# A change to a kernel

A Trainium2 kernel in raw Bass. Each change is traced through the code before it is run; then its result is given, and at the end why.

## The inputs

From the reference program:

~~~python
D_MODEL = 1024
BATCH = 1
SEQ = 256
DEPTH = 2
HEAD_DIM = 64
FOX_HEADS = 4
SB_HEADS = 4
MLA_HEADS = 4
MLA_Q_RANK = 256
MLA_KV_RANK = 128
MLA_NOPE_DIM = 64
MLA_ROPE_DIM = 32
MLA_V_DIM = 128
ROPE_THETA = 10000.0
BLOCK_Q = 128
FOX_W = FOX_HEADS * HEAD_DIM
SB_W = SB_HEADS * HEAD_DIM
MLA_W = MLA_HEADS * MLA_V_DIM
MIX_W = FOX_W + SB_W + MLA_W
IN_SPLITS = (FOX_W, FOX_W, FOX_W, FOX_HEADS, SB_W, SB_W, SB_W, MLA_Q_RANK, MLA_KV_RANK, MLA_ROPE_DIM)
IN_W = sum(IN_SPLITS)
PEER_HEADS = 8
PEER_NKEYS = 128
PEER_EXPERTS = PEER_NKEYS * PEER_NKEYS
PEER_QDIM = 128
PEER_TOPK = 16
TOKEN_CHUNK = 128
PLE_DIM = 256
EPS = 1e-6
kernel_name = "hymba_fox_stickbreak_mla_peer_trunk"
_drawn_inputs = setup_inputs
def setup_inputs(seed: int = 0) -> dict:
    key = jax.random.key(seed)
    ks = jax.random.split(key, 24)
    f32 = jnp.float32
    def normal(k, shape, scale):
        return jax.random.normal(k, shape, f32) * scale
    def gain(k, shape):
        return 1.0 + 0.02 * jax.random.normal(k, shape, f32)
    return {
        "x": normal(ks[0], (BATCH, SEQ, D_MODEL), 1.0),
        "p": normal(ks[1], (DEPTH, BATCH, SEQ, PLE_DIM), 1.0),
        "positions": jnp.broadcast_to(jnp.arange(SEQ, dtype=jnp.int32), (BATCH, SEQ)),
        "norm_mix_g": gain(ks[2], (DEPTH, D_MODEL)),
        "w_in": normal(ks[3], (DEPTH, D_MODEL, IN_W), D_MODEL ** -0.5),
        "b_forget": jax.random.uniform(ks[4], (DEPTH, FOX_HEADS), f32, 1.0, 5.0),
        "mla_q_norm_g": gain(ks[5], (DEPTH, MLA_Q_RANK)),
        "w_uq": normal(ks[6], (DEPTH, MLA_Q_RANK, MLA_HEADS * (MLA_NOPE_DIM + MLA_ROPE_DIM)), MLA_Q_RANK ** -0.5),
        "mla_kv_norm_g": gain(ks[7], (DEPTH, MLA_KV_RANK)),
        "w_ukv": normal(ks[8], (DEPTH, MLA_KV_RANK, MLA_HEADS * (MLA_NOPE_DIM + MLA_V_DIM)), MLA_KV_RANK ** -0.5),
        "mix_out_norm_g": gain(ks[9], (DEPTH, MIX_W)),
        "w_o": normal(ks[10], (DEPTH, MIX_W, D_MODEL), MIX_W ** -0.5),
        "norm_ffn_g": gain(ks[11], (DEPTH, D_MODEL)),
        "peer_w_query": normal(ks[12], (DEPTH, D_MODEL, PEER_HEADS * PEER_QDIM), D_MODEL ** -0.5),
        "peer_sub_keys": normal(ks[13], (DEPTH, PEER_HEADS, 2, PEER_NKEYS, PEER_QDIM // 2), (PEER_QDIM // 2) ** -0.5),
        "peer_u": normal(ks[14], (DEPTH, PEER_EXPERTS, D_MODEL), D_MODEL ** -0.5),
        "peer_v": normal(ks[15], (DEPTH, PEER_EXPERTS, D_MODEL), PEER_HEADS ** -0.5),
        "w_ple": normal(ks[16], (DEPTH, PLE_DIM, D_MODEL), PLE_DIM ** -0.5),
        "ple_norm_g": gain(ks[17], (DEPTH, D_MODEL)),
        "w_ple_gate": normal(ks[18], (DEPTH, D_MODEL, D_MODEL), D_MODEL ** -0.5),
        "final_norm_g": gain(ks[19], (D_MODEL,)),
    }
def setup_inputs(seed=0):
    import zlib
    import numpy as np
    out = dict(_drawn_inputs(seed))
    spreads = {}
    factors = {'mla_q_norm_g': 2.987, 'ple_norm_g': 24.427, 'final_norm_g': 8.086}
    for name, (base, spread) in spreads.items():
        noise = np.random.default_rng([zlib.crc32(name.encode()), seed]).standard_normal(out[name].shape)
        drawn = base * np.exp(spread * noise) if base else spread * noise
        out[name] = __import__('jax').numpy.asarray(drawn.astype(out[name].dtype))
    for name, factor in factors.items():
        out[name] = (out[name] * factor).astype(out[name].dtype)
    return out
~~~

## The kernel

This version passes the check below. Parts that the changes do not touch are left out, as marked.

~~~python
from contextlib import ExitStack
import numpy as np
import concourse.bass as bass
from concourse import mybir
ALU = mybir.AluOpType
ACT = mybir.ActivationFunctionType
AX_X = mybir.AxisListType.X
F32 = mybir.dt.float32
I32 = mybir.dt.int32
U32 = mybir.dt.uint32
P = 128
D = 1024
KT = D // P
SEQ, TILES, DEPTH = 256, 2, 2
STEPS = DEPTH * TILES
HEADS, HD = 4, 64
NOPE, ROPE, VD = 64, 32, 128
QK = NOPE + ROPE
QR, KVR = 256, 128
# ... lines 20 to 26 left out
WRING, WSLOT = 3, 2048
# ... lines 28 to 39 left out
C_ID, C_LE, C_GT, C_STRICT, C_LATER, C_BLOCK, C_FREQ, C_IOTA, C_ONE = 0, 128, 256, 384, 512, 640, 704, 720, 736
C_W = 737
HALF_P, HALF_D = P // 2, D // 2
TILES_PE = [(0, 0), (1, 1), (1, 0), (0, 1)]
G_MIX, G_Q, G_KV, G_OUT, G_PLE, G_FFN, G_W = 0, 8, 10, 11, 19, 27, 35
# ... lines 45 to 132 left out
        turn = Shares(stream, w)
# ... lines 134 to 158 left out
def trunk(nc, x, p_t, pos, gains, forget_b, ffn_g, final_g, w_in, w_latent, w_out, w_query, keys,
          rows, w_ple, w_gate, consts, out):
    with ExitStack() as ctx:
        def sb(name, shape, dt=F32):
            return ctx.enter_context(nc.sbuf_tensor(name, shape, dt))
        def sem(name):
            return ctx.enter_context(nc.semaphore(name))
        ring = sb("ring", [P, RING, 2 * D])
        wring = sb("wring", [P, WRING, WSLOT])
        h = sb("h", [P, TILES, D])
        hT = sb("hT", [P, KT, P])
        y = sb("y", [P, D])
        xc = sb("xc", [P, 2, D])
        wa = sb("wa", [P, 2048])
        wb = sb("wb", [P, 2048])
        cst = sb("cst", [P, C_W])
        gn = sb("gn", [P, DEPTH, G_W])
        fb = sb("fb", [P, DEPTH, HEADS])
# ... lines 177 to 179 left out
        lifts = sb("lifts", [P, TILES, D])
# ... lines 181 to 198 left out
        inv = sb("inv", [P, 4, 3])
        top_v = sb("top_v", [P, 2 * PH, TOPK])
        top_i = sb("top_i", [P, 2 * PH, TOPK], U32)
        best_v = sb("best_v", [P, PH, TOPK])
        gsum = sb("gsum", [P, 2, PH])
# ... lines 204 to 209 stand in the diff
        diag = sb("diag", [P, RING, HALF_P])
        acc = ctx.enter_context(nc.psum_tensor("acc", [P, 2, 512], F32))
        bank = [ctx.enter_context(nc.psum_tensor(f"bank{i}", [P, 512], F32)) for i in range(6)]
        ident = cst[:, C_ID:C_ID + P]
        tri_le = cst[:, C_LE:C_LE + P]
        tri_gt = cst[:, C_GT:C_GT + P]
        ones = cst[:, C_ONE:C_ONE + 1].broadcast_to([P, P])
        strict = cst[:, C_STRICT:C_STRICT + P]
        not_later = cst[:, C_LATER:C_LATER + P]
        iota = cst[:, C_IOTA:C_IOTA + TOPK]
        block_id = cst[:, C_BLOCK:C_BLOCK + HALF_P]
# ... lines 221 to 223 left out
        logb = wb[:, 0:1024].rearrange("p (t c) -> p t c", t=2)
        lom = wb[:, 1024:2048].rearrange("p (t c) -> p t c", t=2)
        mla_s = wb[:, 1024:2048].rearrange("p (h k) -> p h k", h=HEADS)
        gate_s = wb[:, 0:1024]
        qTs = wb[:, 256:768].rearrange("p (g two c) -> p g two c", g=2, two=2)
        qTf = wb[:].rearrange("p (g x) -> p g x", g=2)[:, :, 768:1024].rearrange("p g (two c) -> p g two c", two=2)
        query_room = wb[:, 256:1024], wb[:, 1792:2048]
        gain_blocks = wa[:, 0:1024].rearrange("p (k c) -> p k c", k=KT)
        final_gain = held[:, 2, 0:D]
        lat = wa[:, 512:512 + QR + KVR]
        latT = wa[:, 0:3 * P].rearrange("p (k c) -> p k c", k=3)
        rot = wb[:, 0:(HEADS + 1) * ROPE].rearrange("p (h c) -> p h c", h=HEADS + 1)
        rot_p = wa[:, 1024:1024 + 4 * (HEADS + 1) * HALF].rearrange("p (i h c) -> p i h c", i=4, h=HEADS + 1)
# ... lines 237 to 242 stand in the diff
        part_f, part_id = (y[:, i * 256:(i + 1) * 256].rearrange("p (h two k) -> p h two k", two=2, h=PH) for i in range(2))
        part_i = part_f.bitcast(U32)
        best_f, spare_f = (y[:, 256 + i * 128:256 + (i + 1) * 128].rearrange("p (h k) -> p h k", h=PH) for i in range(2))
        best_i = best_f.bitcast(U32)
        pT = tuple(lifts[:, 1, i * 512:(i + 1) * 512].rearrange("p (a s) -> p a s", a=2) for i in range(DEPTH))
        kTf = (kTf0[:], lifts[:, 0, 0:256].rearrange("p (g c) -> p g c", g=2))
        kTs = (kTs0[:], lifts[:, 0, 256:512].rearrange("p (g c) -> p g c", g=2))
# ... lines 250 to 258 left out
        sig_tail = wb[:, 0:1024].rearrange("p (r n) -> p r n", r=2)
        turned_tail = ((bank[0][:, 0:256], bank[0][:, 256:512]), (bank[1][:, 0:256], acc[:, 0, 0:256]))
        gate_parts = (bank[3], acc[:, 1, :])
# ... lines 262 to 276 left out
        def score(hp, s):
            hd, half = divmod(hp, 2)
            b, col = divmod(hd, 4)
            if s == 0:
# ... lines 281 to 287 stand in the diff
        held_keys_in = sem("held_keys_in")
        first_gain_in = sem("first_gain_in")
        final_gain_in = sem("final_gain_in")
        gain_blocks_ready = sem("gain_blocks_ready")
# ... lines 292 to 312 left out
        zeroed = sem("zeroed")
        angles_ready = sem("angles_ready")
        trig_ready = sem("trig_ready")
        normed = sem("normed")
# ... lines 317 to 320 left out
        cum_copied = sem("cum_copied")
        slab_in = [sem(f"slab_in{k}") for k in range(KT)]
        slab_used = sem("slab_used")
# ... lines 324 to 329 stand in the diff
        logf_ready = sem("logf_ready")
        cum_ready = sem("cum_ready")
        latent_turned = sem("latent_turned")
# ... lines 333 to 389 left out
        def front_banks(s):
            return [acc[:, 0, :], acc[:, 1, :], bank[4][:, :], bank[5][:, :]] if s == 1 else [b[:, :] for b in bank[2:6]]
        def waiter(eng):
            seen = {}
            def next_of(s, n=1):
                seen[s.name] = seen.get(s.name, 0) + n
                eng.wait_ge(s, seen[s.name])
            return next_of
        @block.sync
        def _(sp):
# ... lines 400 to 408 stand in the diff
                load(ring[:, k, 0:IN_W], w_in[0, k * P:(k + 1) * P, :], slab_in[k])
                if k == 1:
                    load(h[:, 1, :], x[P:2 * P, :], x_in[1])
# ... lines 412 to 422 left out
            def load_out(l):
                for k in range(OUT_HELD, KT // 2):
                    load(slab(KT // 2 + k - OUT_HELD), source["out"](l, k), held_in[KT // 2 + k - OUT_HELD])
            def load_p(l):
                load(pT[l], p_t[l * 2 * P:(l + 1) * 2 * P, :].rearrange("(a p) s -> p a s", p=P), pT_in[l])
            for n, (kind, k, s) in enumerate(order):
# ... lines 429 to 431 left out
                if n == 0:
                    load(held_latent[:], source["latent"](0, 0), held_latent_in)
                if n == WRING:
                    for i in range(KT // 2):
                        load(slab(i), source["query"](0, i), held_in[i])
                    load(held_keys[:], source["keys"](0, 0), held_keys_in)
# ... lines 438 to 440 left out
                if (kind, k, s) == ("in", 6, TILES):
                    sp.wait_ge(latent_done, TILES)
                    load(held_latent[:], source["latent"](1, 0), held_latent_in)
                if (kind, k, s) == ("in", 4, TILES):
                    load_out(1)
                if (kind, k, s) == ("out", 0, TILES):
                    for i in range(KT // 2):
                        load(slab(i), source["query"](1, i), held_in[i])
                    load(held_keys[:], source["keys"](1, 0), held_keys_in)
                if (kind, k, s) == ("gate", 2, STEPS - 2):
                    sp.wait_ge(query_ready, len(CHUNKS[0]) + 2 * (STEPS - 1))
                    load_p(1)
                    load(slab(0), source["ple"](l, 0), held_in[0])
                    load(slab(1), source["gate"](l, KEPT), held_in[1])
                src = source[kind](l, k)
                if len(src.shape) == 3:
                    dst = wring[:, n % WRING, :].rearrange("p (a n) -> p a n", a=2)
                else:
                    dst = wring[:, n % WRING, 0:src.shape[1]]
                sp.dma_start(dst, src).then_inc(weight_in[n % WRING], 16)
                if n == WRING - 1:
                    load_out(0)
                    load(xc[:, 0, :], ffn_g[0].partition_broadcast(P), first_gain_in)
            sp.wait_ge(ids_ready, chunks_until(STEPS - 1))
            sp.wait_ge(row_used, (STEPS - 1) * PAIRS + 1)
            load(final_gain, final_g.partition_broadcast(P), final_gain_in)
            for c in range(2):
                load(gain_tail[rows_of(c), :], final_g[cols_of(c)].partition_broadcast(HALF_P), gain_tail_in)
# ... lines 469 to 476 left out
        def _(pool):
# ... lines 478 to 495 left out
        def _(pe):
# ... lines 497 to 505 left out
            def experts(step, k):
# ... lines 507 to 509 left out
                if step == STEPS - 1 and k >= WHOLE:
                    r = (k - WHOLE) // TAIL
                    for c in range(2):
                        last = pe.matmul(acc[rows_of(c), r, :], diag[:, j, :], ring[:, j, D:][:, cols_of(c)],
# ... lines 514 to 516 left out
                for r, c in TILES_PE:
                    last = pe.matmul(acc[rows_of(c), r, :], diag[rows_of(r), j, :], ring[rows_of(r), j, D:][:, cols_of(c)],
                                     start=False, stop=True, skip_group_check=True)
                last.then_inc(row_used, 1)
            def begin(w):
# ... lines 522 to 524 left out
                else:
                    next_of(heads_ready, 6)
                for r, c in TILES_PE:
                    pe.matmul(acc[rows_of(c), r, :], block_id[rows_of(r), :], h[rows_of(r), w % 2, cols_of(c)],
                              start=True, stop=True, skip_group_check=True)
            def turn_half(src, half):
                for k in range(half * KT // 2, (half + 1) * KT // 2):
                    last = pe.transpose(bank[half][:, k % 4 * P:k % 4 * P + P], src[:, k * P:(k + 1) * P], ident)
                last.then_inc(turned, 1)
            def turn_rows(src):
                for half in range(2):
                    turn_half(src, half)
            def project(s, part, k, w, hT_s):
                b = front_banks(s)
# ... lines 539 to 550 left out
            def head_scores(s, qT, kT, width, fox):
                l, t = layer_tile(s)
                for kt in range(t + 1):
                    for hd in range(HEADS):
                        o = bank[kt][:, hd * P:(hd + 1) * P]
                        keys_at = slice(kt * P, (kt + 1) * P)
                        if fox:
                            pe.matmul(o, qT[:, hd // 2, hd % 2, :], kT[kt][:, hd // 2, :], start=True, stop=False)
                            last = pe.matmul(o, ident[:, hd:hd + 1].broadcast_to([P, P]), FT[:, keys_at],
                                             start=False, stop=True)
                        else:
                            last = pe.matmul(o, qT[0:width, hd, :], kT[kt][0:width, hd, :], start=True, stop=True)
                last.then_inc(scored, 1)
            def turn_probs(s, src):
                l, t = layer_tile(s)
                next_of(probs_ready, HEADS)
                for kt in range(t + 1):
                    for hd in range(HEADS):
                        last = pe.transpose(bank[2 + kt][:, hd * P:(hd + 1) * P], src[:, hd, kt * P:(kt + 1) * P], ident)
                last.then_inc(probs_turned, 1)
            def weigh(s, dst, src, v, width):
                l, t = layer_tile(s)
                for hd in range(HEADS):
                    for kt in range(t + 1):
                        last = pe.matmul(dst[:, hd * width:(hd + 1) * width], src[:, kt, hd * P:(hd + 1) * P],
                                         v(kt, hd), start=(kt == 0), stop=(kt == t))
                last.then_inc(attended, 1)
# ... lines 578 to 588 stand in the diff
                        next_of(hT_ready)
                    if s == 0:
                        pe.wait_ge(slab_in[k], 16)
                        w = ring[:, k, :]
# ... lines 593 to 598 left out
                    elif k == KT - 1:
                        last.then_inc(projected, 1)
                    turn()
            ahead_turn = [0]
# ... lines 603 to 608 stand in the diff
            def columns(first, end):
                if first == 0:
                    next_of(hT_ready, 2)
                for k in range(first, end):
# ... lines 613 to 615 left out
            def sums(s):
# ... lines 617 to 620 left out
                if t:
                    pe.matmul(cum[:, 0:HEADS], ones, logf[:, 0, :], start=False, stop=True)
                last = pe.matmul(cum[0:HEADS, P:2 * P], logf[:, t, :], tri_le, start=True, stop=(t == 0))
                if t:
                    last = pe.matmul(cum[0:HEADS, P:2 * P], logf[:, 0, :], ones, start=False, stop=True)
                last.then_inc(cum_ready, 1)
            def leave(s, turn):
# ... lines 628 to 632 left out
                next_of(normed)
                for k in range(3):
                    last = pe.transpose(turned_lat[:, k * P:(k + 1) * P], lat[:, k * P:(k + 1) * P], ident)
# ... lines 636 to 642 left out
            def turn_group(g):
                next_of(group_in)
                for k in (2 * g, 2 * g + 1):
                    last = pe.transpose(bank[5][:, k * P:(k + 1) * P], y[:, k * P:(k + 1) * P], ident)
                last.then_inc(group_turned, 1)
            def project_out(s, k, between=None):
# ... lines 649 to 655 left out
                for c in range(2):
                    for a in range(2):
                        last = pe.matmul(out_banks(s)[g][0][c][:, :], hT[:, 2 * k + a, :],
                                         w[:, a * D + c * 512:a * D + c * 512 + 512],
# ... lines 660 to 668 left out
            def turn_rest():
                next_of(normed)
                for k in range(KT // 2, KT):
                    last = pe.transpose(bank[2][:, k % 4 * P:k % 4 * P + P], y[:, k * P:(k + 1) * P], ident)
                last.then_inc(turned, 1)
            def query_group(g, first=0, end=KT // 2):
                heads = range(*CHUNKS[0][g])
                for k in range(first, end):
# ... lines 677 to 680 left out
                    for a in range(2):
                        for i, hd in enumerate(heads):
                            last = pe.matmul(query_place(g)[:, i * P:(i + 1) * P],
                                             held[:, k, :][:, a * D + hd * P:a * D + (hd + 1) * P], hT[:, 2 * k + a, :],
# ... lines 685 to 698 left out
            def rest(s, turn):
                l, t = layer_tile(s)
                if s == 1:
                    next_of(heads_ready, 2)
                    pe.wait_ge(scores_read, len(CHUNKS[0]))
                else:
# ... lines 705 to 711 stand in the diff
                for k in range(2):
# ... lines 713 to 718 stand in the diff
                last.then_inc(latent_done, 1)
                turn()
                if s == 0:
                    next_of(cum_copied)
                head_scores(s, qTf, kTf, HD, True)
# ... lines 724 to 726 left out
                for b, src in ((4, qf), (5, kf)):
                    for hd in range(HEADS):
                        last = pe.transpose(bank[b][0:QK, hd * P:(hd + 1) * P], src[:, hd, :], ident)
# ... lines 730 to 734 left out
                for kt in range(t + 1):
                    for pair in range(HEADS // 2):
                        last = pe.matmul(bank[kt][:, pair * 2 * P:(pair + 1) * 2 * P], kTs[kt][:, pair, :],
                                         qTs[:, pair, :, :], start=True, stop=True)
# ... lines 739 to 748 left out
                weigh(s, bank[4], probsT, lambda kt, hd: vf[kt][:, hd * HD:(hd + 1) * HD], HD)
                next_of(lom_ready)
                for kt in range(t + 1):
                    last = pe.matmul(bank[2 + kt][:, :], tri_gt, lom[:, kt, :], start=True, stop=(kt == t))
                    for later in range(kt + 1, t + 1):
                        last = pe.matmul(bank[2 + kt][:, :], ones, lom[:, later, :], start=False, stop=(later == t))
# ... lines 755 to 764 left out
                weigh(s, bank[4][:, 256:512], soft, lambda kt, hd: vs[kt][:, hd * HD:(hd + 1) * HD], HD)
# ... lines 766 to 782 left out
                if s > 0:
                    next_of(normed)
                    turn_rows(y)
# ... lines 786 to 793 left out
                if s > 0:
                    next_of(gain_blocks_ready)
                    next_of(gain_room)
                    for c in range(2):
                        last = pe.matmul(bank[2 + c][:, :], ones, wa[:, c * 512:(c + 1) * 512], start=True, stop=True)
# ... lines 799 to 924 left out
            def tail(row):
# ... lines 926 to 962 left out
                for at, dst in zip((0, TAIL_COLS), gate_parts):
                    gates(1, 0, KT, dst, TAIL_COLS, at)
# ... lines 965 to 969 left out
        def _(act):
            next_of = waiter(act)
            def experts(step, k):
# ... lines 973 to 981 left out
                act.activation(act_w[:, j:j + 1], g, ACT.Copy,
                               scale=gel[:, j:j + 1]).then_inc(weighted, 1)
                act.wait_ge(weighted, n + 1)
                act.activation(diag[:, j, :], block_id, ACT.Copy, scale=act_w[:, j:j + 1]).then_inc(diag_ready, 1)
# ... lines 986 to 990 left out
            def exps(s, src, slot, scale):
                l, t = layer_tile(s)
                next_of(peak_ready)
                for hd in range(HEADS):
                    act.activation(src[:, hd, 0:(t + 1) * P], src[:, hd, 0:(t + 1) * P], ACT.Exp,
                                   bias=peak[:, slot, hd:hd + 1], scale=scale,
                                   accum_out=den[:, slot, hd:hd + 1]).then_inc(probs_ready, 1)
            def copy_probsT(s):
                l, t = layer_tile(s)
                next_of(probs_turned)
                for kt in range(t + 1):
                    act.activation(probsT[:, kt, :], bank[2 + kt][:, :], ACT.Copy).then_inc(probsT_ready, 1)
            def copy_heads(s, groups=2):
                l, t = layer_tile(s)
                here = slice(t * P, (t + 1) * P)
                for b, qT, kT in list(zip(front_banks(s), (qTf, qTs), (kTf, kTs)))[0:groups]:
                    q2 = b[:, 0:256].rearrange("p (g c) -> p g c", g=2)
                    for half in range(2):
                        r = slice(half * HD, (half + 1) * HD)
                        act.activation(qT[r, :, half, :], q2[r, :, :], ACT.Copy).then_inc(heads_ready, 1)
                    act.activation(kT[t], b[:, 256:512].rearrange("p (g c) -> p g c", g=2),
                                   ACT.Copy).then_inc(heads_ready, 1)
            ahead_turn = [0]
            def ahead():
                n = ahead_turn[0]
                ahead_turn[0] += 1
                if n == 1:
# ... lines 1018 to 1020 left out
                    act.activation(table_spare[:], ident[:, 0:1], ACT.Exp).then_inc(act_done, 1)
# ... lines 1022 to 1027 left out
            def leave(s, turn):
                l, t = layer_tile(s)
                if s == 0:
                    act.wait_ge(zeroed, 3)
# ... lines 1032 to 1036 left out
                if s > 1:
                    wait_products(act, "in", s)
                next_of(forget_in)
                act.activation(zf[:, 2, :], zf[:, 1, :], ACT.Exp, scale=-1.0).then_inc(act_done, 1)
# ... lines 1041 to 1053 stand in the diff
                turn()
            def rest(s, turn):
                l, t = layer_tile(s)
                here = slice(t * P, (t + 1) * P)
# ... lines 1058 to 1062 left out
                r = inv[:, 1, 1:2]
                for c in range(2):
                    kv = bank[3 + c][:, 0:384].rearrange("p (h c) -> p h c", h=2)
                    act.activation(kf[:, 2 * c:2 * c + 2, 0:NOPE], kv[:, :, 0:NOPE], ACT.Copy, scale=r).then_inc(latent_copied, 1)
                    act.activation(vm[t][:, 2 * c:2 * c + 2, :], kv[:, :, NOPE:NOPE + VD], ACT.Copy,
                                   scale=r).then_inc(latent_copied, 1)
                if s == 0:
                    q3 = bank[2][:, 0:384].rearrange("p (h c) -> p h c", h=HEADS)
                    next_of(rot_left)
                    act.activation(qf[:, :, 0:NOPE], q3[:, :, 0:NOPE], ACT.Copy, scale=inv[:, 1, 0:1]).then_inc(latent_copied, 1)
# ... lines 1073 to 1076 left out
                for kt in range(t + 1):
                    act.activation(lom[:, kt, :], bank[kt][:, :], ACT.Abs, scale=FOX_SCALE).then_inc(act_done, 1)
                next_of(act_done, t + 1)
                for kt in range(t + 1):
                    act.activation(lom[:, kt, :], lom[:, kt, :], ACT.Exp, scale=-1.0).then_inc(act_done, 1)
# ... lines 1082 to 1086 left out
                act.activation(qTm[0:QK, :, :], bank[4][0:QK, :].rearrange("p (h c) -> p h c", h=HEADS),
                               ACT.Copy).then_inc(full_ready, 1)
                act.activation(kTm[t][0:QK, :, :], bank[5][0:QK, :].rearrange("p (h c) -> p h c", h=HEADS),
                               ACT.Copy).then_inc(full_ready, 1)
# ... lines 1091 to 1103 left out
                for _ in (HOPS + REST)[11:-1]:
# ... lines 1105 to 1107 left out
                for c in range(2) if s else ():
                    next_of(query_half)
                    act.activation(queryT[:, 4 * c:4 * c + 4, :], bank[2 + c][:, :].rearrange("p (h c) -> p h c", h=4),
                                   ACT.Copy).then_inc(query_ready, 1)
                turn()
            def copy_query(g):
# ... lines 1114 to 1117 left out
                act.activation(queryT[:, query_slot(a, 0):query_slot(a, 0) + z - a, :],
                               query_place(g).rearrange("p (h c) -> p h c", h=z - a), ACT.Copy).then_inc(query_ready, 1)
            def choose(s, c, turn):
# ... lines 1121 to 1125 left out
                for _ in CHOOSE[4:]:
                    turn()
                if s == 1 and c < 2:
# ... lines 1129 to 1132 left out
                    for half in range(2):
                        act.activation(lifts[:, c, half * 512:(half + 1) * 512], bank[2 + half][:, :],
                                       ACT.Copy).then_inc(lift_copied, 1)
            def gate_exps(s, c):
                next_of(gate_in)
                hs = gate_heads(s, c)
                if hs:
                    if (s, c) == (0, 0):
                        next_of(scale_ready)
                    act.activation(best_v[:, hs], best_v[:, hs], ACT.Exp,
                                   scale=ffn_r[:, s % 2:s % 2 + 1]).then_inc(gate_exp, 1)
# ... lines 1144 to 1146 left out
            def begin(w):
                if w == 0:
                    act.activation(table_spare[:], ident[:, 0:1], ACT.Gelu).then_inc(act_done, 1)
# ... lines 1150 to 1154 left out
                    act.wait_ge(zeroed, 5)
# ... lines 1156 to 1158 left out
                for c in range(2):
                    act.activation(h[rows_of(1), (w - 1) % 2, cols_of(c)], acc[rows_of(c), 1, :],
                                   ACT.Copy).then_inc(acc_read_act, 1)
            def embed(s, turn):
                for _ in embed_turns(s):
                    turn()
                act.activation(table_spare[:], ident[:, 0:1], ACT.Sigmoid).then_inc(act_done, 1)
                next_of(act_done)
                next_of(ple_r)
                for c in range(2):
# ... lines 1169 to 1172 left out
                    act.activation(gate_s[:, c * 512:(c + 1) * 512], bank[2 + c][:, :], ACT.Sigmoid,
                                   scale=inv[:, 1, 0:1]).then_inc(sig_ready, 1)
            def lift(s):
                if s == STEPS - 1:
                    for r in range(2):
                        act.activation(xc_tail[1][rows_of(r), :], xc[rows_of(1), 1, :], ACT.Copy).then_inc(xc_tail_ready, 1)
            def tail(row):
                for i in range(TAIL):
                    row(i)
                act.activation(table_spare[:], ident[:, 0:1], ACT.Sigmoid).then_inc(act_done, 1)
# ... lines 1183 to 1185 left out
                act.activation(sig_tail[:, 0, :], bank[2][:, :], ACT.Sigmoid, scale=ffn_r[:, 0:1]).then_inc(tail_sig, 1)
                for i, part in enumerate(gate_parts):
                    act.wait_ge(tail_gated, 2 + i)
                    act.activation(sig_tail[:, 1, i * TAIL_COLS:(i + 1) * TAIL_COLS], part[:, 0:TAIL_COLS], ACT.Sigmoid,
                                   scale=ffn_r[:, 1:2]).then_inc(tail_sig, 1)
                act.wait_ge(tail_scaled, 1)
                act.activation(result_tail[:, 0, :], sig_tail[:, 0, :], ACT.Copy, scale=inv[:, 1, 0:1]).then_inc(act_done, 1)
# ... lines 1193 to 1198 left out
        def _(dve):
            next_of = waiter(dve)
            def link(ins):
                ins.then_inc(dve_done, 1)
                next_of(dve_done)
            def experts(step, k):
# ... lines 1205 to 1213 left out
                dve.tensor_tensor_reduce(out=u, in0=u, in1=x, scale=1.0, scalar=0.0,
                                         op0=ALU.mult, op1=ALU.add, accum_out=pre[:, j:j + 1]).then_inc(dotted, 1)
            def rsqrt(n, done=dve_done, half=ssq, at=0):
                v = half[:, at:at + n]
                g, a, b = (inv[:, i, at:at + n] for i in range(1, 4))
                link(dve.tensor_scalar(g.bitcast(U32), v.bitcast(U32), 1, None, ALU.logical_shift_right))
                link(dve.tensor_scalar(g.bitcast(I32), g.bitcast(I32), -1.0, float(0x5ef759df - 2 ** 31), ALU.mult, ALU.add))
                for i in range(3):
                    if n == 1 and half is ssq:
                        link(dve.tensor_scalar(b, g, g, v, ALU.mult, ALU.mult))
                    else:
                        link(dve.tensor_tensor(a, g, g, ALU.mult))
                        link(dve.tensor_tensor(b, a, v, ALU.mult))
                    last = dve.scalar_tensor_tensor(out=g, in0=b, scalar=1.5, in1=g, op0=ALU.subtract, op1=ALU.mult)
                    s = done if i == 2 else dve_done
                    last.then_inc(s, 1)
                    next_of(s)
            def half_mean(out, src, i, size, share):
                return dve.tensor_tensor_reduce(out=out, in0=src, in1=src, scale=0.5 / size, scalar=0.5 * EPS * share,
                                                op0=ALU.mult, op1=ALU.add, accum_out=ssq[:, i:i + 1])
            def squares(src, i, junk, size, share=1.0):
                link(half_mean(junk, src, i, size, share))
            def norm_rows(src):
                squares(src, 0, y[:, :], D)
                rsqrt(1)
                dve.tensor_scalar(y[:, :], src, inv[:, 1, 0:1], None, ALU.mult).then_inc(normed, 1)
            def copy_hT(gain, hT=hT):
                for c in range(2):
                    next_of(turned)
                    src = bank[c][:, :].rearrange("p (k c) -> p k c", k=4)
                    if gain is None:
                        ins = dve.tensor_copy(hT[:, 4 * c:4 * c + 4, :], src)
                    else:
                        g = gain[:, 4 * c:4 * c + 4].unsqueeze(2).broadcast_to([P, 4, P])
                        ins = dve.tensor_tensor(hT[:, 4 * c:4 * c + 4, :], src, g, ALU.mult)
                    ins.then_inc(hT_ready, 1)
            def peaks(s, dst, slot, scale, fox):
                l, t = layer_tile(s)
                next_of(scored)
                for kt in range(t + 1):
                    src = bank[kt][:, :].rearrange("p (h k) -> p h k", h=HEADS)
                    o = dst[:, :, kt * P:(kt + 1) * P]
                    later = strict.unsqueeze(1).broadcast_to([P, HEADS, P])
                    if fox:
                        link(dve.tensor_tensor(o, src, F8[:, :].unsqueeze(2).broadcast_to([P, HEADS, P]), ALU.add))
                        if kt == t:
                            link(dve.scalar_tensor_tensor(out=o, in0=later, scalar=NEG, in1=o, op0=ALU.mult, op1=ALU.add))
                    elif kt == t:
                        link(dve.scalar_tensor_tensor(out=o, in0=later, scalar=NEG, in1=src, op0=ALU.mult, op1=ALU.add))
                    else:
                        link(dve.tensor_copy(o, src))
                link(dve.tensor_reduce(peak[:, slot, :], dst[:, :, 0:(t + 1) * P], AX_X, ALU.max))
                dve.tensor_scalar(peak[:, slot, :], peak[:, slot, :], -scale, None, ALU.mult).then_inc(peak_ready, 1)
            def copy_group(g, l):
                k = 2 * g
                next_of(group_turned)
                gain = gn[:, l, G_OUT + k:G_OUT + k + 2].unsqueeze(2).broadcast_to([P, 2, P])
                dve.tensor_tensor(hT[:, k:k + 2, :], bank[5][:, k * P:(k + 2) * P].rearrange("p (k c) -> p k c", k=2),
                                  gain, ALU.mult).then_inc(group_hT, 1)
            def normalised(dst, src, slot, width):
                next_of(probs_ready, HEADS)
                link(dve.reciprocal(den[:, slot, :], den[:, slot, :]))
                dve.tensor_tensor(dst, src.rearrange("p (h c) -> p h c", h=HEADS),
                                  den[:, slot, :].unsqueeze(2).broadcast_to([P, HEADS, width]),
                                  ALU.mult).then_inc(group_in, 1)
            def angles():
                link(dve.tensor_copy(posf[:], posi[:]))
                for t in range(TILES):
                    link(dve.tensor_scalar(ang[:, t, :], cst[:, C_FREQ:C_FREQ + HALF], posf[:, t:t + 1], None, ALU.mult))
                magic = 1.5 * 2.0 ** 23
                link(dve.tensor_scalar(turns_n[:], ang[:], float(1 / (2 * np.pi)), magic, ALU.mult, ALU.add))
                link(dve.tensor_scalar(turns_n[:], turns_n[:], magic, None, ALU.subtract))
                rest = 2 * np.pi
                for bits in (6, 14, 22, None):
                    part = float(np.float32(rest)) if bits is None else float(np.floor(rest * 2.0 ** (bits - 0)) / 2.0 ** (bits - 0))
                    rest -= part
                    link(dve.scalar_tensor_tensor(out=ang[:].rearrange("p t c -> p (t c)"),
                                                  in0=turns_n[:].rearrange("p t c -> p (t c)"), scalar=-part,
                                                  in1=ang[:].rearrange("p t c -> p (t c)"), op0=ALU.mult, op1=ALU.add))
# ... lines 1293 to 1298 left out
                dve.tensor_scalar(n2, n2, -1.0, float(np.pi / 2), ALU.mult, ALU.add).then_inc(angles_ready, 1)
            def front(s, turn):
                l, t = layer_tile(s)
                if s == 0:
# ... lines 1303 to 1314 stand in the diff
                else:
                    for _ in FRONT[1:]:
                        turn()
                if s:
                    for a in query_room:
                        dve.memset(a, 0.0).then_inc(zeroed, 1)
            ahead_turn = [0]
            def ahead():
# ... lines 1323 to 1332 stand in the diff
                l, t = layer_tile(s)
                if s == 0:
                    dve.wait_ge(projected, 1)
                elif s == 1:
                    dve.wait_ge(slab_used, KT)
                else:
# ... lines 1339 to 1358 stand in the diff
                    forgets(s)
                rsqrt(2, latent_r)
                if s > 0:
                    forgets(s)
                turn()
                next_of(cum_ready)
                cum = leave_banks(s)[0]
                link(dve.tensor_scalar(F8[:], cum[:, 0:HEADS], 1.0 / FOX_SCALE, None, ALU.mult))
                dve.tensor_scalar(FT[0:HEADS, t * P:(t + 1) * P], cum[0:HEADS, P:2 * P], -1.0 / FOX_SCALE, None,
# ... lines 1368 to 1380 stand in the diff
                dve.scalar_tensor_tensor(out=logf[:, t, :], in0=zf[:, 0, :], scalar=0.0, in1=zf[:, 2, :], op0=ALU.min,
                                         op1=ALU.subtract).then_inc(logf_ready, 1)
            def rest(s, turn):
# ... lines 1384 to 1388 left out
                r = inv[:, 1, 0:1]
                dve.tensor_scalar(rot[:, 0:HEADS, :], q3[:, :, NOPE:QK], r, None, ALU.mult).then_inc(rot_left, 1)
# ... lines 1391 to 1395 left out
                x1, x2 = rot[:, :, 0:HALF], rot[:, :, HALF:ROPE]
                c_, s_ = (a[:, t, :].unsqueeze(1).broadcast_to([P, HEADS + 1, HALF]) for a in (cos, sin))
# ... lines 1398 to 1401 left out
                link(dve.tensor_tensor(rotated[:, :, HALF:ROPE], rot_p[:, 2], rot_p[:, 3], ALU.add))
                dve.tensor_copy(qf[:, :, NOPE:QK], rotated[:, 0:HEADS, :])
                dve.tensor_copy(kf[:, :, NOPE:QK],
                                rotated[:, HEADS:HEADS + 1, :].broadcast_to([P, HEADS, ROPE])).then_inc(rotated_ready, 1)
# ... lines 1406 to 1411 left out
                for kt in range(t + 1):
# ... lines 1413 to 1415 left out
                    link(dve.scalar_tensor_tensor(out=lom[:, kt, :], in0=b, scalar=-FOX_SCALE, in1=logb[:, kt, :],
                                                  op0=ALU.mult, op1=ALU.add))
                    if kt == 0:
                        turn()
                strict4 = strict.unsqueeze(1).broadcast_to([P, HEADS, P])
# ... lines 1421 to 1423 left out
                link(dve.tensor_tensor(logb3, logb3, not_later.unsqueeze(1).broadcast_to([P, HEADS, P]), ALU.add))
# ... lines 1425 to 1427 left out
                normalised(y[:, 0:256].rearrange("p (h c) -> p h c", h=HEADS), bank[4][:, 0:256], 0, HD)
                next_of(rest_ready)
                for kt in range(t + 1):
                    ins = dve.tensor_tensor(logb[:, kt, :], logb[:, kt, :], bank[2 + kt][:, :], ALU.add)
# ... lines 1432 to 1440 left out
                if s == 0:
                    next_of(group_in, 2)
                    for i in range(2):
                        squares(y[:, i * 256:(i + 1) * 256], i, wa[:, 512:768], 256)
                    rsqrt(2)
# ... lines 1446 to 1453 left out
                dve.tensor_tensor(y[:, 512:1024].rearrange("p (h c) -> p h c", h=HEADS),
                                  bank[5][:, :].rearrange("p (h c) -> p h c", h=HEADS),
                                  den[:, 1, :].unsqueeze(2).broadcast_to([P, HEADS, VD]), ALU.mult).then_inc(normed, 1)
                turn()
                turn()
                if s == 0:
                    next_of(turned)
                    dve.tensor_tensor(hT[:, KT // 2:, :], bank[2][:, :].rearrange("p (k c) -> p k c", k=4),
                                      gn[:, l, G_OUT + KT // 2:G_OUT + KT].unsqueeze(2).broadcast_to([P, 4, P]),
# ... lines 1463 to 1488 left out
                if s == 0:
                    for a in query_room:
                        dve.memset(a, 0.0).then_inc(zeroed, 1)
# ... lines 1492 to 1497 left out
            def add_out(s, i):
# ... lines 1499 to 1505 left out
                for c in range(2):
# ... lines 1507 to 1516 left out
                    if i == 2:
# ... lines 1518 to 1520 left out
                        dve.tensor_tensor(xs[:, c * 512:(c + 1) * 512], part, gain, ALU.mult).then_inc(normed, 1)
            def scale_rows(s):
# ... lines 1523 to 1526 left out
                scale = dve.tensor_copy(ffn_r[:, s % 2:s % 2 + 1], inv[:, 1, 0:1])
                if s == 0:
                    scale.then_inc(scale_ready, 1)
# ... lines 1530 to 1571 left out
            def pick(s, c, turn):
# ... lines 1573 to 1617 left out
                dve.tensor_scalar(ids[:, s % 2, cols].rearrange("p (h k) -> p h k", h=n), a, float(l * EXPERTS), None, ALU.add).then_inc(ids_ready, 1)
# ... lines 1619 to 1630 left out
            def begin(w):
# ... lines 1632 to 1635 left out
                for c in range(2):
                    dve.tensor_copy(h[rows_of(0), (w - 1) % 2, cols_of(c)], acc[rows_of(c), 0, :]).then_inc(acc_read, 1)
# ... lines 1638 to 1682 left out
            def tail(row):
                def copy(r):
                    dve.wait_ge(row_used, STEPS * PAIRS - TAIL * (1 - r))
                    for half in range(2):
                        cols = slice(half * 256, (half + 1) * 256)
                        dve.tensor_copy(h_tail[:, r, cols], acc[:, r, cols]).then_inc(tail_copied, 1)
                    dve.wait_ge(tail_copied, 2 * r + 2)
                    tail_square(h_tail[:, r, :], r)
                def tail_square(src, i, share=0.5):
                    half_mean(wb[:, 1024:1024 + src.shape[1]], src, i, D, share).then_inc(tail_squares, 1)
                    next_of(tail_squares)
                def gains(r):
                    gain = gn[:, 1, G_PLE:G_PLE + KT].rearrange("p (c j) -> p j c", c=2)
                    for half in range(2):
# ... lines 1697 to 1700 left out
                        dst = hT[:, 4 * r + 2 * half:4 * r + 2 * half + 2, :].rearrange("p j (c n) -> p j c n", c=2)
                        dve.tensor_tensor(dst, src, gain[:, js, :].unsqueeze(3).broadcast_to([P, 2, 2, HALF_P]),
                                          ALU.mult).then_inc(tail_hT, 1)
                def keep_r():
                    next_of(tail_total)
                    rsqrt(2, half=bank[0][:, 0:2])
                    dve.tensor_copy(ffn_r[:, 0:2], inv[:, 1, 0:2]).then_inc(tail_r, 1)
                def add(r, made, cols, i):
# ... lines 1709 to 1755 left out
def kernel(x, p, positions, norm_mix_g, w_in, b_forget, mla_q_norm_g, w_uq, mla_kv_norm_g, w_ukv,
# ... lines 1757 to 1763 left out
    gains = np.concatenate([slabs(norm_mix_g), slabs(mla_q_norm_g), slabs(mla_kv_norm_g),
# ... lines 1765 to 1794 left out
~~~

## The check

Each version is built for the chip and then run in the instruction-level simulator with its race detector on. The run must end, and the outputs must be finite and agree with the reference within bounds. A version can fail by a data race, a semaphore race, a deadlock, NaN or inf, wrong values, a read of memory that it has not written, or a refusal by the build. The simulator fills memory that was never written with NaN and refuses most reads of bytes that still belong to an earlier tile.

## Change 1, to the kernel above

~~~diff
--- before.py
+++ after.py
@@ -204,6 +204,7 @@
         gate = sb("gate", [P, 2, PAIRS])
         ids = sb("ids", [P, 2, PAIRS], I32)
         table_spare = sb("table_spare", [P, 1])
+        first_r = sb("first_r", [P, 1])
         pre = sb("pre", [P, RING])
         gel = sb("gel", [P, RING])
         act_w = sb("act_w", [P, RING])
@@ -237,6 +238,7 @@
         rotated = wa[:, 1600:1600 + (HEADS + 1) * ROPE].rearrange("p (h c) -> p h c", h=HEADS + 1)
         qf = wb[:, 1024:1024 + HEADS * QK].rearrange("p (h c) -> p h c", h=HEADS)
         kf = wb[:, 1408:1408 + HEADS * QK].rearrange("p (h c) -> p h c", h=HEADS)
+        first_diag, first_row = wb[:, 1024:1024 + P], wb[:, 1024 + P:1024 + 2 * P]
         qTm = y[:, 512:1024].rearrange("p (h c) -> p h c", h=HEADS)
         sin, cos = ang, turns_n
         top_f = top_i[:].bitcast(F32)
@@ -281,7 +283,11 @@
                 return bank[half][:, col * P:(col + 1) * P]
             return bank[4 * half + b][:, col * P:(col + 1) * P]
         x_in = [sem(f"x_in{t}") for t in range(TILES)]
+        ident_in = sem("ident_in")
+        gains_in = sem("gains_in")
         consts_in = sem("consts_in")
+        row_scale = sem("row_scale")
+        row_scale_turned = sem("row_scale_turned")
         small_in = sem("small_in")
         pT_in = [sem(f"pT_in{l}") for l in range(DEPTH)]
         held_latent_in = sem("held_latent_in")
@@ -324,6 +330,7 @@
         latent_r = sem("latent_r")
         ple_r = sem("ple_r")
         heads_ready = sem("heads_ready")
+        stick_heads_ready = sem("stick_heads_ready")
         forget_in = sem("forget_in")
         forget_ln = sem("forget_ln")
         latents_left = sem("latents_left")
@@ -400,9 +407,10 @@
             def load(dst, src, s):
                 sp.dma_start(dst, src).then_inc(s, 16)
             load(h[:, 0, :], x[0:P, :], x_in[0])
+            load(cst[:, 0:P], consts[:, 0:P], ident_in)
+            load(gn[:], gains, gains_in)
             load(ring[:, 0, 0:IN_W], w_in[0, 0:P, :], slab_in[0])
-            load(cst[:], consts, consts_in)
-            load(gn[:], gains, consts_in)
+            load(cst[:, P:], consts[:, P:], consts_in)
             load(fb[:], forget_b.partition_broadcast(P), small_in)
             load(posi[:], pos, small_in)
             for k in range(1, KT):
@@ -578,11 +586,14 @@
             def front(s, turn):
                 if s == 0:
                     pe.wait_ge(zeroed, 1)
-                    for _ in range(4):
+                    for _ in range(2):
                         pe.matmul(bank[5][:, :], wb[:, 256:384], wb[:, 256:768], start=True, stop=True)
-                    pe.wait_ge(consts_in, 32)
-                next_of(normed)
-                turn_rows(y)
+                    pe.wait_ge(ident_in, 16)
+                    pe.wait_ge(x_in[0], 16)
+                    turn_rows(h[:, 0, :])
+                else:
+                    next_of(normed)
+                    turn_rows(y)
                 turn()
                 for k in range(KT):
                     if k % (KT // 2) == 0:
@@ -603,6 +614,10 @@
             def ahead():
                 n = ahead_turn[0]
                 ahead_turn[0] += 1
+                if n == 2:
+                    pe.wait_ge(consts_in, 16)
+                    pe.wait_ge(row_scale, 1)
+                    pe.matmul(acc[:, 0, 0:P], ones, first_diag, start=True, stop=True).then_inc(row_scale_turned, 1)
                 if n == 3:
                     next_of(normed)
                     turn_rows(y)
@@ -705,7 +720,7 @@
                     next_of(latT_ready)
                     if s > 0:
                         next_of(cum_copied)
-                    next_of(heads_ready, 8)
+                    next_of(heads_ready, 8 if s else 5)
                 if t == 0:
                     next_of(held_latent_in, 16)
                 w = held_latent
@@ -713,6 +728,7 @@
                     pe.matmul(bank[2][:, 0:384], latT[:, k, :], w[:, k * 384:(k + 1) * 384], start=(k == 0), stop=(k == 1))
                 if s == 0:
                     sums(0)
+                    pe.wait_ge(stick_heads_ready, 3)
                 for c in range(2):
                     last = pe.matmul(bank[3 + c][:, 0:384], latT[:, 2, :], w[:, 768 + c * 384:768 + (c + 1) * 384],
                                      start=True, stop=True)
@@ -1041,13 +1057,12 @@
                 next_of(act_done)
                 if s:
                     act.activation(zf[:, 2, :], zf[:, 2, :], ACT.Ln, bias=1.0).then_inc(forget_ln, 1)
-                if s != 1:
-                    if s:
-                        act.wait_ge(zeroed, 3 + 2 * s)
-                    copy_heads(s, 2 if s else 1)
+                if s > 1:
+                    act.wait_ge(zeroed, 3 + 2 * s)
+                    copy_heads(s)
                 next_of(latents_left)
                 for dst, b in zip((vf, vs), front_banks(s)[2:]):
-                    act.activation(dst[t], b[:, 0:256], ACT.Copy).then_inc(heads_ready, 1)
+                    act.activation(dst[t], b[:, 0:256], ACT.Copy, scale=1.0 if s else first_r[:, 0:1]).then_inc(heads_ready, 1)
                 if s == 0:
                     act.activation(zf[:, 2, :], zf[:, 2, :], ACT.Ln, bias=1.0).then_inc(forget_ln, 1)
                 turn()
@@ -1303,12 +1318,17 @@
                     for a in (*query_room, FT[:]):
                         dve.memset(a, 0.0).then_inc(zeroed, 1)
                     dve.wait_ge(zeroed, 3)
-                    dve.wait_ge(x_in[0], 16)
-                norm_rows(h[:, t, :])
-                if s == 0:
-                    dve.wait_ge(consts_in, 32)
-                turn()
-                copy_hT(gn[:, l, G_MIX:G_MIX + KT])
+                    dve.wait_ge(gains_in, 16)
+                    copy_hT(gn[:, l, G_MIX:G_MIX + KT])
+                    turn()
+                    squares(h[:, 0, :], 0, y[:, :], D)
+                    rsqrt(1)
+                    link(dve.tensor_copy(first_r[:, 0:1], inv[:, 1, 0:1]))
+                    dve.tensor_scalar(first_diag, ident, first_r[:, 0:1], None, ALU.mult).then_inc(row_scale, 1)
+                else:
+                    norm_rows(h[:, t, :])
+                    turn()
+                    copy_hT(gn[:, l, G_MIX:G_MIX + KT])
                 if s == TILES:
                     for c in range(NEAR, len(CHUNKS[1])):
                         pick(1, c, turn)
@@ -1323,10 +1343,13 @@
                 n = ahead_turn[0]
                 ahead_turn[0] += 1
                 if n == 1:
+                    dve.wait_ge(x_in[1], 16)
+                    norm_rows(h[:, 1, :])
+                    dve.wait_ge(row_scale_turned, 1)
+                    link(dve.tensor_copy(first_row, acc[:, 0, 0:P]))
+                    dve.wait_ge(consts_in, 16)
                     dve.wait_ge(small_in, 32)
                     angles()
-                    dve.wait_ge(x_in[1], 16)
-                    norm_rows(h[:, 1, :])
                 if n == 4:
                     copy_hT(gn[:, 0, G_MIX:G_MIX + KT], hT_next)
             def leave(s, turn):
@@ -1339,20 +1362,31 @@
                     wait_products(dve, "in", s)
                 b4, b5 = front_banks(s)[2:]
                 z = zf[:, 0, :]
-                link(dve.tensor_tensor(z, b4[:, 256:260], fb[:, l, :], ALU.add))
+                if s == 0:
+                    link(dve.scalar_tensor_tensor(out=z, in0=b4[:, 256:260], scalar=first_r[:, 0:1], in1=fb[:, l, :],
+                                                  op0=ALU.mult, op1=ALU.add))
+                else:
+                    link(dve.tensor_tensor(z, b4[:, 256:260], fb[:, l, :], ALU.add))
                 dve.scalar_tensor_tensor(out=zf[:, 1, :], in0=z, scalar=-1.0, in1=z, op0=ALU.mult,
                                          op1=ALU.max).then_inc(forget_in, 1)
-                link(dve.tensor_copy(lat[:, 0:QR], b5[:, 256:512]))
-                dve.tensor_copy(lat[:, QR:], b4[:, 260:388]).then_inc(normed, 1)
-                dve.tensor_copy(rot[:, HEADS, :], b4[:, 388:420]).then_inc(latents_left, 1)
+                if s == 0:
+                    link(dve.tensor_scalar(lat[:, 0:QR], b5[:, 256:512], first_r[:, 0:1], None, ALU.mult))
+                    dve.tensor_scalar(lat[:, QR:], b4[:, 260:388], first_r[:, 0:1], None, ALU.mult).then_inc(normed, 1)
+                    dve.tensor_scalar(rot[:, HEADS, :], b4[:, 388:420], first_r[:, 0:1], None, ALU.mult).then_inc(latents_left, 1)
+                else:
+                    link(dve.tensor_copy(lat[:, 0:QR], b5[:, 256:512]))
+                    dve.tensor_copy(lat[:, QR:], b4[:, 260:388]).then_inc(normed, 1)
+                    dve.tensor_copy(rot[:, HEADS, :], b4[:, 388:420]).then_inc(latents_left, 1)
                 next_of(latents_left)
                 if s == 0:
-                    stick_heads()
+                    first_heads(0, qTf, kTf, heads_ready)
                 turn()
                 next_of(latent_turned)
                 dve.tensor_tensor(latT[:], leave_banks(s)[1][:, 0:384].rearrange("p (k c) -> p k c", k=3),
                                   gn[:, l, G_Q:G_Q + 3].unsqueeze(2).broadcast_to([P, 3, P]),
                                   ALU.mult).then_inc(latT_ready, 1)
+                if s == 0:
+                    first_heads(1, qTs, kTs, stick_heads_ready)
                 squares(lat[:, 0:QR], 0, wa[:, 1024:1024 + QR], QR)
                 squares(lat[:, QR:], 1, wa[:, 1024:1024 + KVR], KVR)
                 if s == 0:
@@ -1368,13 +1402,15 @@
                                   ALU.mult).then_inc(cum_copied, 1)
                 next_of(cum_copied)
                 turn()
-            def stick_heads():
-                b = front_banks(0)[1]
+            def first_heads(i, qT, kT, ready):
+                b = front_banks(0)[i]
                 q2 = b[:, 0:256].rearrange("p (g c) -> p g c", g=2)
                 for half in range(2):
                     r = slice(half * HD, (half + 1) * HD)
-                    dve.tensor_copy(qTs[r, :, half, :], q2[r, :, :]).then_inc(heads_ready, 1)
-                dve.tensor_copy(kTs[0], b[:, 256:512].rearrange("p (g c) -> p g c", g=2)).then_inc(heads_ready, 1)
+                    dve.tensor_tensor(qT[r, :, half, :], q2[r, :, :], first_row[r, :].unsqueeze(1).broadcast_to([HD, 2, P]),
+                                      ALU.mult).then_inc(ready, 1)
+                dve.tensor_tensor(kT[0], b[:, 256:512].rearrange("p (g c) -> p g c", g=2),
+                                  first_row.unsqueeze(1).broadcast_to([P, 2, P]), ALU.mult).then_inc(ready, 1)
             def forgets(s):
                 l, t = layer_tile(s)
                 next_of(forget_ln)
~~~

### Trace

1. Hunks in order.
- `first_r`: new SBUF [128,1] fp32.
- `first_diag, first_row`: names for wb[:,1024:1152] and wb[:,1152:1280].
- Semaphores: `ident_in`, `gains_in`, `row_scale`, `row_scale_turned`, `stick_heads_ready` are added. `consts_in` now counts one DMA.
- SP: `cst[:, 0:P]`, `gn`, slab 0, then `cst[:, P:]`.
- PE front(0): two warm-up matmuls, then transposes of raw `h[:, 0, :]` into bank[0], bank[1].
- PE ahead n==2: ones × `first_diag` into acc[:,0,0:128].
- PE rest: `heads_ready` 5 at s==0, and `stick_heads_ready` 3 before the kv matmuls.
- ACT leave: no copy of heads at s==0; the v copies take a scale.
- DVE front(0): hT from raw rows, then the statistic, `first_r`, `first_diag`.
- DVE ahead n==1: norm of h1, copy to `first_row`, then angles.
- DVE leave(0): scaled latents, `first_heads(0)` and `first_heads(1)`.

2. Is each input loaded before its first read? PE waits `ident_in` 16 and `x_in[0]` 16, then transposes. DVE waits `gains_in` 16, and `copy_hT` does `next_of(turned)`, which PE raises only after those two waits. So `squares(h[:, 0, :], ...)` and the read of `ident` for `first_diag` follow both loads, although DVE waits for neither itself. `ones` (column 736) lies in the second part, and PE has `pe.wait_ge(consts_in, 16)` at n==2. `angles()` reads C_FREQ after `dve.wait_ge(consts_in, 16)` and `small_in` 32. Each separate semaphore has exactly one DMA of 16, so no partial completion of two transfers can mix. Whether an omitted line still waits for `consts_in` 32 cannot be seen.

3. Does the order of turns deadlock? The sharing code is left out; one `ahead` per turn in step 0 fits the printed calls. PE: turn 0 after the transposes, turn 1 after k=0, turn 2 after k=1, turn 3 after k=2. DVE: both halves of hT, turn 0, statistic, `row_scale` = 1, then `FRONT[1:]` gives n=1. PE at n=2 needs `row_scale` 1, which DVE raises before its n=1. DVE at n=1 raises `normed` and waits `row_scale_turned` 1, which needs hT_ready 1, the first slabs and `row_scale`. None of them depends on DVE's n=1, so there is no cycle. PE n=3 then waits `normed`.

4. Do the `normed` counts still agree? The former first pair (DVE `norm_rows`, PE `next_of`) vanishes on both sides for s==0. PE now waits 1 at n=3, met by `norm_rows(h[:, 1, :])`, and 2 in leave(0), met by the `lat[:, QR:]` write. `turned` stays at 2 for h0 and 2 for h1; `hT_ready` likewise.

5. May PE at n=3 overwrite bank[0] and bank[1] while DVE still reads them for h0? Of `hT_ready`, PE has waited only 1 by then. The `normed` wait comes after DVE's second `copy_hT` followed by many completed, linked DVE instructions. The Vector queue is strict FIFO. The read is finished.

6. acc[:,0,0:128]: who else touches it? Step 1 projects into `front_banks(1)[0]` = acc[:,0,:]. Its first columns need `next_of(hT_ready, 2)` from `copy_hT(..., hT_next)` at DVE n==4, later than `link(dve.tensor_copy(first_row, acc[:, 0, 0:P]))`, whose completion DVE waits for. The same bank is therefore not accessed by PE and DVE together, as the PSUM page demands. The matmul has start=True, so no old bits matter. Its result is sum over p of diag[p,j] = r_j on every partition.

7. wb[:,1024:1280]: lifetime. Memsets cover 256:1024 and 1792:2048; `qTs` is 256:768, `qTf` 768:1024 and 1792:2048, `rot` 0:160. Only `qf` (1024:1408) overlaps. ACT writes `qf` after `rot_left`, which DVE raises in rest, after `first_heads(1)` and its linked successors. PE read `first_diag` before the `latent_done` that follows. No printed writer falls between the copy and the last read. A few lines of angles() are omitted, but its printed scratch is posf, ang and turns_n.

8. Are the heads complete before use? `first_heads(0)` gives 3, the two ACT v copies give 2, total 5, and PE waits 5 before bank[2] is overwritten. bank[3] is read by `first_heads(1)`; PE waits `stick_heads_ready` 3 before `bank[3 + c]`. `sums(0)` now comes before that wait: is its bank bank[3]? `leave_banks` is left out. Its [1] member is written by the latent transposes before any heads wait; the printed lines do not name [0], so this remains a small unknown. DVE reaches `forgets(0)`, which raises logf_ready, after `first_heads(1)` in its queue, and PE's `sums(0)` consumes logf from there. Even if the bank were bank[3], the read of bank[3] would therefore be complete by then. That settles the question, whichever bank it is.

9. Later counts of `heads_ready`: step 0 raised 8 and waited 8, and now raises 5 and waits 5. Step 1 adds its 2, and the s>1 path still raises 6+2 and waits 8, so the cumulative waits of PE stay aligned. PE waits for logf before `cum_ready`; DVE waits `cum_ready` only after `forgets`, so no cycle arises.

10. Values. Banks 2 and 3 hold features on partitions and tokens on columns, so `first_row` is the right factor for q and k. v, forget, kv, rope and Q latent have tokens on partitions, so `first_r` is right. All of 0:256, 256:260, 260:388, 388:420 of b4 and both halves of b5 are scaled once. Bias `fb` is added after the scale. `first_r` keeps the statistic after `inv` is reused, and its copy is linked. Zero halves of `qTf`/`qTs`: DVE itself waits `zeroed` 3.

11. Legality. `first_heads` has one PSUM input and one SBUF input, fp32, with matching shapes [64,2,128] or [128,2,128]. The other new DVE forms have one PSUM tensor and a [P,1] scalar. ACT reads `first_r` after `latents_left`, raised by DVE after the copy. Growth of SBUF is 4 bytes per partition before padding; the total cannot be formed.

12. Does y clash? DVE uses y as junk for h0, links it, then writes y for h1. PE reads h, not y, for the first transposes, and reads y only after `normed` 1.

13. Weighing: no fault was found. The riskiest new access is the acc bank used for `first_row`, closed by the linked copy ahead of `hT_ready` for `hT_next`. Remaining doubt lies in omitted waits on `consts_in` or `heads_ready` and in the turn sharing. The forecast is that the version passes.

Verdict before the run: it passes the check (chance of passing: 85 in 100).

### Result

The version passed the check.

## Why change 1 passed

A near version failed with a semaphore race:

~~~text
SemaphoreRace: PE (I-2390) waits for semaphore $171 heads_ready >= 5, which can be met by Activation (I-6349) (incremented it to 4), Activation (I-6350) (incremented it to 5) and also by DVE (I-10048) (incremented it to 6), DVE (I-10049) (incremented it to 7), DVE (I-10050) (incremented it to 8): on hardware the wait may pass after either.
~~~

From that version to this one:

~~~diff
--- before.py
+++ after.py
@@ -331,4 +331,5 @@
         ple_r = sem("ple_r")
         heads_ready = sem("heads_ready")
+        stick_heads_ready = sem("stick_heads_ready")
         forget_in = sem("forget_in")
         forget_ln = sem("forget_ln")
@@ -728,5 +729,5 @@
                 if s == 0:
                     sums(0)
-                    next_of(heads_ready, 3)
+                    pe.wait_ge(stick_heads_ready, 3)
                 for c in range(2):
                     last = pe.matmul(bank[3 + c][:, 0:384], latT[:, 2, :], w[:, 768 + c * 384:768 + (c + 1) * 384],
@@ -1379,5 +1380,5 @@
                 next_of(latents_left)
                 if s == 0:
-                    first_heads(0, qTf, kTf)
+                    first_heads(0, qTf, kTf, heads_ready)
                 turn()
                 next_of(latent_turned)
@@ -1386,5 +1387,5 @@
                                   ALU.mult).then_inc(latT_ready, 1)
                 if s == 0:
-                    first_heads(1, qTs, kTs)
+                    first_heads(1, qTs, kTs, stick_heads_ready)
                 squares(lat[:, 0:QR], 0, wa[:, 1024:1024 + QR], QR)
                 squares(lat[:, QR:], 1, wa[:, 1024:1024 + KVR], KVR)
@@ -1402,5 +1403,5 @@
                 next_of(cum_copied)
                 turn()
-            def first_heads(i, qT, kT):
+            def first_heads(i, qT, kT, ready):
                 b = front_banks(0)[i]
                 q2 = b[:, 0:256].rearrange("p (g c) -> p g c", g=2)
@@ -1408,7 +1409,7 @@
                     r = slice(half * HD, (half + 1) * HD)
                     dve.tensor_tensor(qT[r, :, half, :], q2[r, :, :], first_row[r, :].unsqueeze(1).broadcast_to([HD, 2, P]),
-                                      ALU.mult).then_inc(heads_ready, 1)
+                                      ALU.mult).then_inc(ready, 1)
                 dve.tensor_tensor(kT[0], b[:, 256:512].rearrange("p (g c) -> p g c", g=2),
-                                  first_row.unsqueeze(1).broadcast_to([P, 2, P]), ALU.mult).then_inc(heads_ready, 1)
+                                  first_row.unsqueeze(1).broadcast_to([P, 2, P]), ALU.mult).then_inc(ready, 1)
             def forgets(s):
                 l, t = layer_tile(s)
~~~

The easiest place to break is PE's wait in `rest(0)`: `next_of(heads_ready, 8 if s else 5)`. Two engines feed it. After `latents_left`, DVE runs `first_heads(0, ...)` (3 increments) while ACT runs the `vf` and `vs` copies (2), with no order between them. In this version those 5 are all the step-0 increments, so 5 means all of them. The second set counts separately on `stick_heads_ready`, awaited as 3 before the `bank[3 + c]` matmuls.

In the near version `first_heads(1, qTs, kTs)` also raised `heads_ready`. DVE reaches it after `next_of(latent_turned)`, and the printed code makes neither that nor `latT_ready` depend on ACT's copies. The message names PE's wait for 5, Activation's increments to 4 and 5, and DVE's to 6, 7 and 8. DVE's 3 plus two of its later 3 also reach 5 with no v copy done. The deciding rule comes from the message: two different sets of increments that nothing orders must not each be able to meet one wait. The lines that prevent it are the declaration of `stick_heads_ready` and the `ready` argument.

On a chip. No chip run of this version is shown, and a pass in the simulator leaves that open.

The trace in hindsight. The forecast was right. Step 8's count of 3 + 2 = 5 decided the heads, but no step asked which engines' increments could meet that 5, so the near version's fault went unseen. Step 7 is false: "Only `qf` (1024:1408) overlaps". `lom` and `mla_s` (both 1024:2048) overlap `first_diag` and `first_row` too. Step 11 is false: "The other new DVE forms have one PSUM tensor and a [P,1] scalar". `first_diag` reads SBUF `ident`, and the copy to `first_row` has no scalar. Steps 3, 8 and 9 leaned on left-out lines: turn sharing, the wait for `logf` in `sums`, and the lines that raise step 1's six further `heads_ready`. The pass settles, for the simulator, the doubts over omitted waits and turn order.

To carry over. When copies feeding one counted wait are split over two engines and a later batch moves behind the wait, check whether the later batch raises the same semaphore without being ordered after the wait or after all the awaited increments; the same total alone does not close this.
